# A change to a kernel

A Trainium2 kernel in Tile for eight cores. Each change is traced through the code before it is run; then its result is given, and at the end why.

## The inputs

From the reference program:

~~~python
D_MODEL = 1024
BATCH = 1
SEQ = 1024
DEPTH = 1
HGRN_EXPAND = 128
HGRN_HEADS = D_MODEL // HGRN_EXPAND
HGRN_DK = HGRN_EXPAND
HGRN_DV = D_MODEL // HGRN_HEADS
HGRN_K_WIDTH = HGRN_HEADS * HGRN_DK
HGRN_V_WIDTH = HGRN_HEADS * HGRN_DV
CHUNK = 64
CONV_CH = D_MODEL
CONV_K = 31
D_FF = 2816
FFN_RESIDUAL = 0.5
N_MOD = 9
EPS = 1e-6
IN_SIZES = (HGRN_K_WIDTH, HGRN_K_WIDTH, HGRN_V_WIDTH, HGRN_V_WIDTH, 2 * CONV_CH, D_MODEL, D_MODEL)
IN_WIDTH = sum(IN_SIZES)
IN_SPLITS = tuple(int(s) for s in np.cumsum(IN_SIZES)[:-1])
kernel_name = "hybrid_hgrn2_conformer_macaron_adaln"
_drawn_inputs = setup_float32
def setup_float32(seed: int = 0) -> dict:
    key = jax.random.key(0)
    ks = jax.random.split(key, 24)
    D, L = D_MODEL, DEPTH
    nrm = lambda k, shape, fan_in: jax.random.normal(k, shape, jnp.float32) * (fan_in ** -0.5)
    gain = lambda k, shape: 1.0 + 0.02 * jax.random.normal(k, shape, jnp.float32)
    small = lambda k, shape: 0.02 * jax.random.normal(k, shape, jnp.float32)
    return {
        "x": jax.random.normal(ks[0], (BATCH, SEQ, D), jnp.float32),
        "c": jax.random.normal(ks[1], (BATCH, D), jnp.float32),
        "ada_w": nrm(ks[2], (L, D, N_MOD * D), D),
        "ada_b": small(ks[3], (L, N_MOD * D)),
        "norm_ffn1": gain(ks[4], (L, D)),
        "ffn1_w_in": nrm(ks[5], (L, D, 2 * D_FF), D),
        "ffn1_w_out": nrm(ks[6], (L, D_FF, D), D_FF),
        "norm_mix": gain(ks[7], (L, D)),
        "mix_w_in": nrm(ks[8], (L, D, IN_WIDTH), D),
        "hgrn_lb": 0.1 * jax.random.normal(ks[9], (L + 1, HGRN_K_WIDTH), jnp.float32),
        "hgrn_g": gain(ks[10], (L, HGRN_V_WIDTH)),
        "hgrn_w_o": nrm(ks[11], (L, HGRN_V_WIDTH, D), HGRN_V_WIDTH),
        "conv_w": nrm(ks[12], (L, CONV_K, CONV_CH), CONV_K),
        "conv_b": small(ks[13], (L, CONV_CH)),
        "conv_ln_g": gain(ks[14], (L, CONV_CH)),
        "conv_ln_b": small(ks[15], (L, CONV_CH)),
        "conv_w_o": nrm(ks[16], (L, CONV_CH, D), CONV_CH),
        "mix_w_out": nrm(ks[17], (L, D, D), D),
        "norm_ffn2": gain(ks[18], (L, D)),
        "ffn2_w_in": nrm(ks[19], (L, D, 2 * D_FF), D),
        "ffn2_w_out": nrm(ks[20], (L, D_FF, D), D_FF),
        "norm_final": gain(ks[21], (D,)),
    }
def setup_float32(seed=0):
    import zlib
    import numpy as np
    out = dict(_drawn_inputs(seed))
    spreads = {}
    factors = {'norm_ffn1': 6.824,
     'norm_mix': 7.402,
     'hgrn_lb': 8.0,
     'hgrn_g': 24.258,
     'conv_b': 64.0,
     'conv_ln_g': 64.0,
     'conv_ln_b': 64.0,
     'norm_ffn2': 25.134,
     'norm_final': 7.779}
    for name, (base, spread) in spreads.items():
        noise = np.random.default_rng([zlib.crc32(name.encode()), seed]).standard_normal(out[name].shape)
        drawn = base * np.exp(spread * noise) if base else spread * noise
        out[name] = __import__('jax').numpy.asarray(drawn.astype(out[name].dtype))
    for name, factor in factors.items():
        out[name] = (out[name] * factor).astype(out[name].dtype)
    return out
def setup_inputs():
    return {k: jnp.asarray(v).astype(jnp.bfloat16) for k, v in setup_float32(0).items()}
~~~

## The kernel

This version passes the check below. Parts that the changes do not touch are left out, as marked.

~~~python
from concourse import mybir
from concourse.masks import make_identity
from concourse.replica_groups import get_cc_xor_peer_info
ACT = mybir.ActivationFunctionType
ALU = mybir.AluOpType
BF = mybir.dt.bfloat16
F32 = mybir.dt.float32
GROUPS = [list(range(8))]
P = 128
EPS = 1e-6
LB_FLOOR = 4.5e-5
CORES = ("core_a", "core_b", "hbm")
RING = 18
NB2 = 7
def input_shard_spec():
    return {
        "x": (None, ("core_a", "core_b"), None),
        "ffn1_w_out": (None, "hbm", None),
        "hgrn_lb": (None, CORES),
        "hgrn_g": (None, CORES),
        "conv_w": (None, None, CORES),
        "conv_b": (None, CORES),
    }
def kernel(tc, ins, outs):
    nc = tc.nc
    sync, act, dve, pool, pe = nc.sync, nc.scalar, nc.vector, nc.gpsimd, nc.tensor
    pid = sync.partition_id()
# ... lines 28 to 30 left out
    def after(i, dep):
        tc.add_manual_dep(i.ins, dep.ins.name, sync_dep, reason="keep the queue free for an exchange")
    def wdma(out, src, gate=None):
        i = sync.dma_start(out=out, in_=src)
        if gate is not None:
            after(i, gate)
        stream.append(i)
        if len(stream) > 3:
            tc.add_manual_dep(i.ins, stream[-4].ins.name, sync_dep, reason="bounded weight queue")
        return i
# ... lines 41 to 46 left out
    ):
        def mm(name="mm"):
            return pp.tile([P, 512], F32, name=name, tag="mm", bufs=4)
        def tp(name="tp"):
            return pp.tile([P, 8, P], BF, name=name, tag="tp", bufs=2)
        def slot(shape, name):
            t = rp.tile([P, 2048], BF, name=name, tag="w")
            v = t[:]
            if len(shape) == 2:
                return v.rearrange("p (a b) -> p a b", a=shape[0])
            return v.rearrange("p (a b c) -> p a b c", a=shape[0], b=shape[1])
        adaw = ins["ada_w"]
        crow = cp.tile([16, P], BF, name="crow")
        act.dma_start(out=crow[0:8, :], in_=ins["c"][0].rearrange("(k p) -> k p", p=P))
        act.dma_start(out=crow[8:16, :], in_=ins["norm_ffn1"][0].rearrange("(k p) -> k p", p=P))
        arow = cp.tile([72, P], BF, name="arow")
        act.dma_start(out=arow[:], in_=ins["ada_b"][0].rearrange("(k p) -> k p", p=P))
        a1 = wp.tile([P, 8, 256], BF, name="a1", tag="f4", bufs=8)
        sync.dma_start(out=a1[:], in_=adaw[0, :, _ds(pid * 256, 256)].rearrange("(k p) c -> p k c", p=P))
        xt = cp.tile([P, 2, 1024], BF, name="xt")
        sync.dma_start(out=xt[:, 0, :], in_=ins["x"][0, _ds(par * P, P), :])
        sync.dma_start(out=xt[:, 1, :], in_=ins["x"][0, _ds(P - par * P, P), :])
        epst = cp.tile([P, 1], F32, name="epst")
        dve.memset(epst[:], EPS)
        warm = cp.tile([P, 1], F32, name="warm")
        act.activation(warm[:], epst[:], ACT.Silu)
        mhalf = cp.tile([P, 1], F32, name="mhalf")
        dve.memset(mhalf[:], -0.5)
        ident = cp.tile([P, P], BF, name="ident")
        make_identity(nc, ident[:])
        cs32 = cp.tile([P, 8], F32, name="cs32")
        cs = cp.tile([P, 8, 2], BF, name="cs")
# ... lines 79 to 84 left out
        nf1_ = cp.tile([P, 8], F32, name="nf1")
        dve.tensor_copy(nf1_[:], cps[:, 0, 8:16])
        nf1 = nf1_[:]
        adab = cp.tile([P, 72], F32, name="adab")
# ... lines 89 to 91 left out
        modT = cp.tile([P, 72], F32, name="modT")
        modb = cp.tile([P, 72], BF, name="modb")
        modl = cp.tile([P, 72], BF, name="modl")
        def modulation(wt, n, base, nm):
            ps = mm("modps")
            for i in range(n):
                for k in range(8):
                    pe.matmul(ps[:, 2 * i : 2 * i + 2], lhsT=wt(k)[:, i * P : (i + 1) * P], rhs=cs[:, k, :],
                              start=(k == 0), stop=(k == 7))
            mine = cp.tile([P, n], F32, name=nm + "mine")
            last = dve.tensor_reduce(out=mine[:], in_=ps[:, 0 : 2 * n].rearrange("p (n t) -> p n t", t=2), op=ALU.add, axis=mybir.AxisListType.X)
            every = cp.tile([P, 8, n], F32, name=nm + "every")
            with tc.collective(replica_groups=GROUPS, shared_outs=[every[:]], sems=1) as cc:
                inc = cc.remote_dma_broadcast_einops(every[:], mine[:], remote_sem=cc.sems[0], repeat="R p f -> S p R f")
                cc.wait_inc(cc.sems[0], inc, acquire=[every[:]])
            w = 8 * n
            dve.tensor_add(modT[:, base : base + w], every[:].rearrange("p r f -> p (r f)"), adab[:, base : base + w])
            return last
        def split_mod(lo, hi):
            dve.tensor_copy(modb[:, lo:hi], modT[:, lo:hi])
            dve.tensor_sub(modl[:, lo:hi], modT[:, lo:hi], modb[:, lo:hi])
        m1_sent = modulation(lambda k: a1[:, k], 2, 0, "m1")
        def scale_of(j, g, nm):
            a = cp.tile([P, 8], F32, name=nm)
            dve.scalar_tensor_tensor(out=a[:], in0=modT[:, 8 * j : 8 * j + 8], scalar=1.0, in1=g, op0=ALU.add, op1=ALU.mult)
            return a
        def square_sum(xin, acc):
            junk = wp.tile([P, 1024], BF, name="junk", tag="b2", bufs=NB2)
            return act.activation(junk[:, 0 : xin.shape[-1]], xin, ACT.Square, scale=1.0 / 32, accum_out=acc)
        def spread(cols, n, nm):
            hi = cp.tile([P, n], BF, name=nm + "h")
            lo = cp.tile([P, n], BF, name=nm + "l")
# ... lines 124 to 126 left out
            for c0 in range(0, n, 4):
                ps = mm(nm)
                for c in range(c0, min(n, c0 + 4)):
                    for t, v in enumerate((hi, lo)):
                        pe.matmul(ps[:, (c - c0) * P : (c - c0 + 1) * P], lhsT=v[:, c : c + 1].to_broadcast([P, P]), rhs=ident[:], start=(t == 0), stop=(t == 1))
                res.append(ps)
            return res
        def rms_halves(halves, nm):
            ss = cp.tile([P, 2], F32, name=nm + "ss")
            for i, hv in enumerate(halves):
                square_sum(hv, ss[:, i : i + 1])
            rs = cp.tile([P, 1], F32, name=nm + "rs")
            dve.tensor_scalar(out=rs[:], in0=ss[:, 1:2], scalar1=ss[:, 0:1], scalar2=EPS, op0=ALU.add, op1=ALU.add)
            pool.tensor_tensor(out=rs[:], in0=rs[:], in1=mhalf[:], op=ALU.pow)
            return rs[:]
        def to_hT(tiles, a, j_sh, outs_, nm):
            n = len(tiles)
            ts = [pp.tile([P, 4, n, P], BF, name="hT" + nm, tag="tp", bufs=2) for _ in range(2)]
            for i, (xin, rs) in enumerate(tiles):
                xn = wp.tile([P, 1024], BF, name="xn", tag="b2", bufs=NB2)
                for h in range(2):
                    dve.tensor_scalar(out=xn[:, h * 512 : h * 512 + 512], in0=xin[:, h * 512 : h * 512 + 512], scalar1=rs, scalar2=None, op0=ALU.mult)
                for k in range(8):
                    pe.transpose(ts[k // 4][:, k % 4, i, :], xn[:, k * P : (k + 1) * P], ident[:])
            for k in range(8):
                sh = modT[:, 8 * j_sh + k : 8 * j_sh + k + 1]
                t = ts[k // 4][:, k % 4].rearrange("p n t -> p (n t)")
                if k >= 4:
                    act.activation(outs_(k), t, ACT.Identity, bias=sh, scale=a[:, k : k + 1])
                else:
                    dve.tensor_scalar(out=outs_(k), in0=t, scalar1=a[:, k : k + 1], scalar2=sh, op0=ALU.mult, op1=ALU.add)
        rs_x = []
        for i in range(2):
            rs = cp.tile([P, 1], F32, name=f"rsx{i}")
# ... lines 161 to 167 left out
        h1 = wp.tile([P, 8, 256], BF, name="h1", tag="f4", bufs=8)
        to_hT([(xt[:, i, :], rs_x[i]) for i in range(2)], A1, 0, lambda k: h1[:, k, :], "1")
        prow = cp.tile([35, P], BF, name="prow")
        prm = cp.tile([P, 35], F32, name="prm")
        wrow = cp.tile([31, P], BF, name="wrow")
        cbrow = cp.tile([1, P], BF, name="cbrow")
        wrow4 = cp.tile([31, 4, 4, 32], BF, name="wrow4")
        cbrow4 = cp.tile([1, 4, 4, 32], BF, name="cbrow4")
        gfin = cp.tile([P, 1024], BF, name="gfin")
        def late_params():
            for n, key in enumerate(("norm_mix", "norm_ffn2", "conv_ln_g", "conv_ln_b")):
                sync.dma_start(out=prow[8 * n : 8 + 8 * n, :], in_=ins[key][0].rearrange("(k p) -> k p", p=P))
            sync.dma_start(out=prow[32:33, :], in_=ins["hgrn_g"][:, :])
            sync.dma_start(out=prow[33:35, :], in_=ins["hgrn_lb"][:, :])
            sync.dma_start(out=wrow[:], in_=ins["conv_w"][0])
            sync.dma_start(out=cbrow[:], in_=ins["conv_b"][:, :])
        nmix, nf2, lng, lnb = (prm[:, 8 * n : 8 + 8 * n] for n in range(4))
        hg = prm[:, 32:33]
        ones = cp.tile([P, P], BF, name="ones")
        after(pool.memset(ones[:], 1.0 / 1024), rs_last)
        ones128 = cp.tile([P, P], BF, name="ones128")
        pool.memset(ones128[:], 1.0 / 128)
        cmask = cp.tile([P, P], BF, name="cmask")
# ... lines 191 to 193 left out
        smask = cp.tile([P, 8, P], F32, name="smask")
        pool.memset(smask[:], 1.0)
        pool.memset(smask[:, :, 0:1], 0.0)
        attS = cp.tile([P, 8, P], BF, name="attS")
        pool.memset(attS[:], 0.0)
        ux = cp.tile([P, 4, 8 + 256], BF, name="ux")
        after(pool.memset(ux[:, :, 0:8], 0.0), rs_last)
        onerow = cp.tile([1, 256], BF, name="onerow")
        pool.memset(onerow[:], 1.0)
        flip = cp.tile([31, 31], BF, name="flip")
# ... lines 204 to 206 left out
        i32 = cp.tile([P, 32], BF, name="i32")
# ... lines 208 to 210 left out
        taps = cp.tile([P, 4, 36], F32, name="taps")
        pool.memset(taps[:], 0.0)
        cd = wp.tile([P, 4, 36, 32], BF, name="cd")
        def conv_matrices():
            pps = tp("pps")
            pe.transpose(pps[:, 0, 0:35], prow[:], ident[0:35, 0:35])
            after(dve.tensor_copy(prm[:], pps[:, 0, 0:35]), last_g)
            for src, dst, n in ((wrow, wrow4, 31), (cbrow, cbrow4, 1)):
                after(dve.tensor_copy(dst[:], src[:].rearrange("k (g c) -> k g c", g=4).unsqueeze(2).to_broadcast([n, 4, 4, 32])), last_g)
            tps = pp.tile([P, 512], F32, name="tps", tag="tp", bufs=2)
            for g in range(4):
                pe.matmul(tps[:, 31 * g : 31 * g + 31], lhsT=wrow4[:, g].rearrange("k p c -> k (p c)"),
                          rhs=flip[:], start=True, stop=True)
            for p in range(4):
                dve.tensor_scalar(out=taps[32 * p : 32 * p + 32, :, p : p + 31],
                                      in0=tps[32 * p : 32 * p + 32, 0:124].rearrange("p (g j) -> p g j", g=4),
                                      scalar1=0.5, scalar2=None, op0=ALU.mult)
            for g in range(4):
                dve.tensor_tensor(out=cd[:, g], in0=taps[:, g, :].unsqueeze(2).to_broadcast([P, 36, 32]),
                                  in1=i32[:].unsqueeze(1).to_broadcast([P, 36, 32]), op=ALU.mult)
        def gate_rows(j, scale, nm):
            g = cp.tile([P, 1024], BF, name=nm)
            for h in range(2):
                ps = mm(nm)
                for k in range(4):
                    q = 8 * j + 4 * h + k
                    for n, part_ in enumerate((modb, modl)):
                        pe.matmul(ps[:, k * P : (k + 1) * P], lhsT=part_[:, q : q + 1].to_broadcast([P, P]), rhs=ident[:], start=(n == 0), stop=(n == 1))
                act.activation(g[:, h * 512 : (h + 1) * 512], ps[:], ACT.Copy, scale=scale)
            return g
        w1 = ins["ffn1_w_in"]
        gT = wp.tile([P, 11, 256], BF, name="gT", tag="gT")
        a2 = wp.tile([P, 8, P], BF, name="a2", tag="b2", bufs=NB2)
        a3 = [wp.tile([P, 4, 768], BF, name="a3", tag="hl", bufs=2) for _ in range(2)]
        for g in range(6):
            fw = 256 if g < 5 else 128
            sl = []
            for s in range(2):
                t = rp.tile([P, 2048], BF, name=f"w1_{g}_{s}", tag="w")
# ... lines 250 to 260 left out
            for f in range(fw // P):
# ... lines 262 to 266 left out
                sa = wp.tile([P, 256], F32, name="sa", tag="b2", bufs=NB2)
                act.activation(sa[:], ps[:, 0:256], ACT.Silu)
                dve_last = dve.tensor_tensor(out=gT[:, 2 * g + f, :], in0=sa[:], in1=ps[:, 256:512], op=ALU.mult)
                if g == 0 and f == 0:
                    last_g = dve_last
            if g == 1:
                modulation(lambda k: a2[:, k], 1, 16, "m2")
                split_mod(16, 24)
            if g == 2:
                conv_matrices()
            if g == 4:
                gr1 = gate_rows(2, 0.5, "gr1")
        scaled = []
        def load_rows(src, nchunk, nm):
            res = []
            for c in range(0, nchunk, 2):
                v = slot((2, 1024), f"{nm}{c}")
                wdma(v, src[c * P : (c + 2) * P, :].rearrange("(a p) b -> p a b", p=P))
                res += [v[:, 0, :], v[:, 1, :]]
            return res
        def scaled_out_weights(src, nchunk, gate, nm, wait=None, eng=dve, spare=0):
            res = []
            for c in range(0, nchunk, 2):
                n = min(2, nchunk - c)
                if c < 2 * spare:
                    t = wp.tile([P, 2048], BF, name=f"{nm}{c}", tag="f4", bufs=8)
                else:
                    t = rp.tile([P, 2048], BF, name=f"{nm}{c}", tag="w")
                v = t[:, 0 : n * 1024].rearrange("p (a b) -> p a b", a=n)
                wdma(v, src[c * P : (c + n) * P, :].rearrange("(a p) b -> p a b", p=P), gate=wait if c == 0 else None)
                for a in range(n):
                    if gate is not None:
                        scaled.append(eng.tensor_tensor(out=v[:, a, :], in0=v[:, a, :], in1=gate[:], op=ALU.mult))
                    res.append(v[:, a, :])
            return res
        wo1 = scaled_out_weights(ins["ffn1_w_out"][0], 11, gr1, "wo1")
        for i in range(2):
            wdma(a3[i][:], adaw[0, 512 * i : 512 * i + 512, _ds(pid * 768 + 3072, 768)].rearrange("(k p) c -> p k c", p=P))
        wm = ins["mix_w_in"]
        wgs = {}
        def load_gates(c):
            for kh in range(2):
                v = slot((4, 512), f"wg{c}{kh}")
                wdma(v, wm[0, kh * 512 : (kh + 1) * 512, 6144 + c * 512 : 6656 + c * 512].rearrange("(k p) c -> p k c", p=P))
                wgs[c, kh] = v
        wmix = {}
        def load_mix(pair, gate=None):
            v = slot((2, 8, P), "wm" + pair[0])
            for n, key in enumerate(pair):
                off = {"q": 0, "f": 1024, "i": 2048, "og": 3072, "ua": 4096, "ub": 5120}[key]
                wdma(v[:, n], wm[0, :, _ds(pid * P + off, P)].rearrange("(k p) c -> p k c", p=P), gate=gate if n == 0 else None)
                wmix[key] = v[:, n]
        load_gates(0)
        load_gates(1)
        load_mix(("f", "q"))
        load_mix(("ub", "ua"))
        part = wp.tile([P, 1024], BF, name="part", tag="b2", bufs=NB2)
        recv = wp.tile([P, 1024], BF, name="recv", tag="b2", bufs=NB2)
        po = [mm("po1"), mm("po1")]
        for c in range(11):
            for h in range(2):
                pe.matmul(po[h][:], lhsT=gT[:, c, 128:256], rhs=wo1[c][:, h * 512 : h * 512 + 512], start=(c == 0), stop=(c == 10))
        modulation(lambda k: a3[k // 4][:, k % 4], 6, 24, "m3")
        split_mod(24, 72)
        act.activation(part[:, 0:512], po[0][:], ACT.Copy)
        dve.tensor_copy(part[:, 512:1024], po[1][:])
        with tc.collective(replica_groups=GROUPS, shared_outs=[recv[:]], sems=1, stream="pair") as cc:
            for arm in tc.SwitchCoreId([mybir.EngineType.Pool], n=128):
                peer = get_cc_xor_peer_info(arm.logical, 1, node_id_4=arm.node_id_4)
                cc.remote_dma(recv[:], part[:], remote_sem=cc.sems[0], pid=peer.peer_pid,
                              routing_id=peer.peer_routing_id, dma_engine_mask=peer.peer_dma_mask)
            cc.wait_inc(cc.sems[0], 16, acquire=[recv[:]])
        po = [mm("po2"), mm("po2")]
        for h in range(2):
            pe.matmul(po[h][:], lhsT=ident[:], rhs=xt[:, 0, h * 512 : h * 512 + 512], start=True, stop=False)
            for c in range(11):
                pe.matmul(po[h][:], lhsT=gT[:, c, 0:128], rhs=wo1[c][:, h * 512 : h * 512 + 512], start=False, stop=(c == 10))
        x1 = wp.tile([P, 1024], F32, name="x1", tag="f4", bufs=8)
        for h in range(2):
            dve.tensor_tensor(out=x1[:, h * 512 : h * 512 + 512], in0=po[h][:], in1=recv[:, h * 512 : h * 512 + 512], op=ALU.add)
        A2 = scale_of(4, nmix, "A2")
        A3 = scale_of(7, nf2, "A3")
        h2 = wp.tile([P, 8, P], BF, name="h2", tag="b2", bufs=NB2)
        rs1 = rms_halves([x1[:, 0:512], x1[:, 512:1024]], "r1")
        to_hT([(x1, rs1)], A2, 3, lambda k: h2[:, k, :], "2")
        hall = [wp.tile([P, 8, 4, P], BF, name="hall", tag="hl", bufs=2) for _ in range(2)]
        with tc.collective(replica_groups=GROUPS, shared_outs=[t[:] for t in hall], sems=2) as cc:
            for i in range(2):
                inc = cc.remote_dma_broadcast_einops(hall[i][:], h2[:, 4 * i : 4 * i + 4, :], remote_sem=cc.sems[i], repeat="R p k t -> S p R k t")
            for i in range(2):
                cc.wait_inc(cc.sems[i], inc, acquire=[hall[i][:]])
        tg = wp.tile([P, 2048], BF, name="tg", tag="f4", bufs=8)
        def merge_gate(c):
            ps = mm("gg")
            for k in range(8):
                pe.matmul(ps[:], lhsT=h2[:, k, :], rhs=wgs[c, k // 4][:, k % 4, :], start=(k == 0), stop=(k == 7))
            act.activation(tg[:, c * 512 : (c + 1) * 512], ps[:], ACT.Tanh, scale=0.5)
        gr2 = gate_rows(5, 0.5, "gr2")
        gr3 = gate_rows(8, 0.5, "gr3")
        merge_gate(0)
        merge_gate(1)
        first_proj = []
        hg2 = cp.tile([P, 1], F32, name="hg2")
        dve.tensor_scalar(out=hg2[:], in0=hg, scalar1=0.5, scalar2=None, op0=ALU.mult)
        def proj_part(ps, key, h, i):
            for k in range(4):
                first_proj.append(pe.matmul(ps[:], lhsT=wmix[key][:, 4 * i + k, :], rhs=hall[i][:, 4 * h : 4 * h + 4, k, :],
                                            start=(i == 0 and k == 0), stop=(i == 1 and k == 3)))
        def proj(key, h):
            if (key, h) in early:
                return early[key, h]
            ps = mm("pj" + key)
            for i in range(2):
                proj_part(ps, key, h, i)
            return ps
# ... lines 382 to 385 left out
        def W(name, dt=BF, tag=None):
            return wp.tile([P, 1024], dt, name=name, tag="b2" if dt == BF else "f4", bufs=NB2 if dt == BF else 8)
        def own(name):
            return wp.tile([P, 1024], BF, name=name)
        H = lambda t, h: t[:, h * 512 : (h + 1) * 512]
        lbs = cp.tile([P, 8], F32, name="lbs")
# ... lines 392 to 403 left out
        kk = own("kk")
        dve.tensor_scalar(out=kk[:], in0=th[:], scalar1=lbs[:, 3:4], scalar2=lbs[:, 2:3], op0=ALU.mult, op1=ALU.add)
        b = W("b", F32)
        dve.tensor_tensor_scan(out=b[:], data0=smask[:].rearrange("p a b -> p (a b)"), data1=lf[:], initial=0.0, op0=ALU.mult, op1=ALU.add)
        load_mix(("i", "og"), gate=first_proj[0])
        load_gates(2)
        load_gates(3)
        def gated(key, out):
            for h in range(2):
                ps = proj(key, h)
                t = wp.tile([P, 512], F32, name="tg" + key, tag="b2", bufs=NB2)
                act.activation(t[:], ps[:], ACT.Tanh, scale=0.5)
                dve.scalar_tensor_tensor(out=H(out, h), in0=t[:], scalar=1.0, in1=ps[:], op0=ALU.add, op1=ALU.mult)
# ... lines 417 to 421 left out
        u4 = wp.tile([P, 4, 256], BF, name="u4", tag="b2", bufs=NB2)
# ... lines 423 to 428 left out
        vt = wp.tile([P, 8, P], BF, name="vt")
# ... lines 430 to 435 left out
        def E(name):
            return wp.tile([P, 1024], BF, name=name, tag="he", bufs=3)
        def X(name):
            return wp.tile([P, 1024], BF, name=name, tag="hx", bufs=6)
        def rel(L, at, nm, eng):
            n = 1024 // L
            bv = b[:].rearrange("p (n l) -> p n l", l=L)
            d = wp.tile([P, 1024], F32, name=nm, tag="f4", bufs=8)
            dv = d[:].rearrange("p (n l) -> p n l", l=L)
            ref = bv[:, :, at : at + 1].to_broadcast([P, n, L])
            eng.tensor_tensor(out=dv, in0=bv, in1=ref, op=ALU.subtract)
            return d, dv
# ... lines 448 to 452 left out
        dd, _ = rel(16, 7, "dD", dve)
# ... lines 454 to 461 left out
        att = [pp.tile([P, 512], F32, name="att", tag="hg", bufs=2) for _ in range(2)]
        A = lambda c: att[c // 4][:, (c % 4) * P : (c % 4 + 1) * P]
# ... lines 464 to 489 left out
        dec = cp.tile([P, 8], F32, name="dec")
# ... lines 491 to 496 left out
        khT = wp.tile([P, 8, P], BF, name="khT", tag="he", bufs=3)
        act.activation(khT[:], khp[:], ACT.Copy)
        U = [pp.tile([P, 512], F32, name="U", tag="hg", bufs=2) for _ in range(2)]
        for c in range(7):
            pe.matmul(U[c // 4][:, (c % 4) * P : (c % 4 + 1) * P], lhsT=khT[:, c, :], rhs=vt[:, c, :], start=True, stop=True)
        S = wp.tile([P, 8, P], F32, name="S", tag="f4", bufs=8)
        Sb = wp.tile([P, 8, P], BF, name="Sb", tag="he", bufs=3)
# ... lines 504 to 512 left out
        og = own("og")
        gated("og", og)
        yo = wp.tile([P, 2, 1024], BF, name="yo", tag="gT")
        yc, oA = yo[:, 0, :], yo[:, 1, :]
        ycv = yc.rearrange("c (n r) -> c r n", r=4)
        for g in range(4):
            py = (pp.tile([P, 512], F32, name="cv", tag="tp", bufs=2) if g < 2 else mm("cv"))[:, 0:256]
# ... lines 520 to 528 left out
        yall = wp.tile([P, 8, P], BF, name="yall", tag="hx", bufs=6)
        oall = wp.tile([P, 8, P], BF, name="oall", tag="hx", bufs=6)
        def a2a(dst, src, stream_=None):
            with tc.collective(replica_groups=GROUPS, shared_outs=[dst[:]], sems=1, stream=stream_) as cc:
                inc = cc.remote_dma_broadcast_einops(dst[:], src, remote_sem=cc.sems[0], rearrange="R p S f -> S p R f")
                cc.wait_inc(cc.sems[0], inc, acquire=[dst[:]])
        a2a(yall, yc.rearrange("p (s t) -> p s t", s=8), "conv")
        wco = load_rows(ins["conv_w_o"][0], 8, "wco")
        wmo = load_rows(ins["mix_w_out"][0], 8, "wmo")
        who = []
        for i in range(2):
            t = wp.tile([P, 4, 1024], BF, name="who", tag="hl", bufs=2)
            for n in range(2):
                r0 = 512 * i + 256 * n
                wdma(t[:, 2 * n : 2 * n + 2, :], ins["hgrn_w_o"][0, r0 : r0 + 256, :].rearrange("(a p) b -> p a b", p=P))
            who += [t[:, n, :] for n in range(4)]
        ET = mybir.EngineType
        with tc.manual_schedule(engines={ET.PE, ET.DVE, ET.Activation, ET.Pool}):
            oq = W("oq", F32)
            sqs = []
            for h in range(2):
# ... lines 550 to 555 left out
                sq = wp.tile([P, 512], BF, name="sq", tag="hx", bufs=6)
# ... lines 557 to 559 left out
            hrs = [cp.tile([P, 4], F32, name=f"hrs{h}") for h in range(2)]
            for h in range(2):
                hms = pp.tile([P, 512], F32, name="hms", tag="hg", bufs=2)
                for c in range(4):
                    pe.matmul(hms[:, c : c + 1], lhsT=sqs[h][:, c * P : (c + 1) * P], rhs=ones128[:, 0:1], start=True, stop=True)
                dve.tensor_scalar(out=hrs[h][:], in0=hms[:, 0:4], scalar1=EPS, scalar2=None, op0=ALU.add)
                pool.tensor_tensor(out=hrs[h][:], in0=hrs[h][:], in1=mhalf[:].to_broadcast([P, 4]), op=ALU.pow)
            merge_gate(2)
            ysq = wp.tile([P, 8, P], BF, name="ysq", tag="b2", bufs=NB2)
# ... lines 569 to 573 left out
            lst = pp.tile([P, 512], F32, name="lst", tag="hg", bufs=2)
# ... lines 575 to 577 left out
            lm = cp.tile([P, 2], F32, name="lm")
            dve.tensor_copy(lm[:, 0:1], lst[:, 0:1])
            lv = cp.tile([P, 1], F32, name="lv")
# ... lines 581 to 586 left out
            yz = wp.tile([P, 8, P], F32, name="yz", tag="f4", bufs=8)
            ys = wp.tile([P, 8, P], BF, name="ys", tag="b2", bufs=NB2)
            for h in range(2):
# ... lines 590 to 592 left out
                for c in range(4 * h, 4 * h + 4):
                    act.activation(ys[:, c, :], yz[:, c, :], ACT.Silu, bias=lnb[:, c : c + 1], scale=lng[:, c : c + 1])
            ya = [mm("ya"), mm("ya")]
            for c in range(8):
                for h in range(2):
                    pe.matmul(ya[h][:], lhsT=oall[:, c, :], rhs=who[c][:, h * 512 : h * 512 + 512], start=(c == 0), stop=(c == 7))
            for c in range(8):
                dve.tensor_tensor(out=wmo[c], in0=wmo[c], in1=gr2[:], op=ALU.mult)
            mg = W("mg", F32)
            for h in range(2):
                dve.scalar_tensor_tensor(out=H(mg, h), in0=H(tg, h), scalar=1.0, in1=ya[h][:], op0=ALU.add, op1=ALU.mult)
            yb = [mm("yb"), mm("yb")]
            mb = W("mb", F32)
            mgb = W("mgb")
            mts = [tp("mt"), tp("mt")]
            mT = wp.tile([P, 8, P], BF, name="mT", tag="b2", bufs=NB2)
            for h in range(2):
                for c in range(8):
                    pe.matmul(yb[h][:], lhsT=ys[:, c, :], rhs=wco[c][:, h * 512 : h * 512 + 512], start=(c == 0), stop=(c == 7))
                dve.scalar_tensor_tensor(out=H(mb, h), in0=tg[:, 1024 + h * 512 : 1536 + h * 512], scalar=1.0, in1=yb[h][:], op0=ALU.add, op1=ALU.mult)
                dve.tensor_tensor(out=H(mgb, h), in0=H(mb, h), in1=H(mg, h), op=ALU.add)
            pm = [mm("pm"), mm("pm")]
            for q in range(2):
                for k in range(4):
                    pe.transpose(mts[q][:, k, :], mgb[:, (4 * q + k) * P : (4 * q + k + 1) * P], ident[:])
                act.activation(mT[:, 4 * q : 4 * q + 4, :], mts[q][:, 0:4, :], ACT.Copy)
            for cs_, hs in (((0, 1, 2, 3), (0, 1)), ((4, 5, 6, 7), (0,)), ((4, 5, 6, 7), (1,))):
                for h in hs:
                    for c in cs_:
                        pe.matmul(pm[h][:], lhsT=mT[:, c, :], rhs=wmo[c][:, h * 512 : h * 512 + 512], start=(c == 0), stop=(c == 7))
            x2 = W("x2", F32)
            for h in range(2):
                dve.tensor_tensor(out=H(x2, h), in0=pm[h][:], in1=H(x1, h), op=ALU.add)
        h3 = wp.tile([P, 8, P], BF, name="h3", tag="b2", bufs=NB2)
        rs2 = rms_halves([H(x2, 0), H(x2, 1)], "r2")
        to_hT([(x2, rs2)], A3, 6, lambda k: h3[:, k, :], "3")
        w2 = ins["ffn2_w_in"]
        g2T = wp.tile([P, 22, P], BF, name="g2T", tag="gT")
        for g in range(6):
            fw = 512 if g < 5 else 256
            pss = []
            for s in range(2):
                sl = []
                kper = 2048 // fw
                for k0_ in range(0, 8, kper):
                    v = slot((kper, fw), f"w2_{g}_{s}_{k0_}")
                    lo = s * 2816 + g * 512
                    wdma(v, w2[0, k0_ * P : (k0_ + kper) * P, lo : lo + fw].rearrange("(k p) c -> p k c", p=P), gate=oA_last if (g, s, k0_) == (0, 0, 0) else None)
                    sl.append(v)
                pss.append(sl)
            nf = fw // P
            ps = [mm("f2"), mm("f2")]
            for f in range(nf):
                for s in range(2):
# ... lines 647 to 649 left out
            sa = wp.tile([P, 512], F32, name="sa2", tag="b2", bufs=NB2)
            act.activation(sa[:, 0:fw], ps[0][:, 0:fw], ACT.Silu)
            dve.tensor_tensor(out=g2T[:, 4 * g : 4 * g + nf, :], in0=sa[:, 0:fw].rearrange("p (f t) -> p f t", f=nf),
                              in1=ps[1][:, 0:fw].rearrange("p (f t) -> p f t", f=nf), op=ALU.mult)
        wo2 = scaled_out_weights(ins["ffn2_w_out"][0], 22, gr3, "wo2", spare=4)
        sync.dma_start(out=gfin[:], in_=ins["norm_final"][:].unsqueeze(0).to_broadcast([P, 1024]))
        po = [mm("po3"), mm("po3")]
        for h in range(2):
            for c in range(22):
                pe.matmul(po[h][:], lhsT=g2T[:, c, :], rhs=wo2[c][:, h * 512 : h * 512 + 512], start=(c == 0), stop=(c == 21))
        x3 = W("x3", F32, "tS")
        for h in range(2):
            dve.tensor_tensor(out=H(x3, h), in0=po[h][:], in1=H(x2, h), op=ALU.add)
        rs3 = rms_halves([H(x3, 0), H(x3, 1)], "r3")
        xg = W("xg", F32)
        xo = W("xo", BF)
        for h in range(2):
            dve.tensor_tensor(out=H(xg, h), in0=H(x3, h), in1=H(gfin, h), op=ALU.mult)
        dve.tensor_scalar(out=H(xo, 0), in0=H(xg, 0), scalar1=rs3, scalar2=None, op0=ALU.mult)
        act.activation(H(xo, 1), H(xg, 1), ACT.Copy, scale=rs3)
        xall = [wp.tile([P, 4, 1024], BF, name="xall", tag="hl", bufs=2) for _ in range(2)]
        for r in range(1, 8):
# ... lines 672 to 685 left out
        for r in range(1, 8):
            (act if r % 2 == 0 else sync).dma_start(out=outs[0][0, r * P : (r + 1) * P, :], in_=xall[r // 4][:, r % 4, :])
def _ds(start, size):
    import concourse.bass as bass
    return bass.ds(start, size)
~~~

## The check

Each version is built for the chip and then run in the instruction-level simulator with its race detector on. The run must end, and the outputs must be finite and agree with the reference within bounds. A version can fail by a data race, a semaphore race, a deadlock, NaN or inf, wrong values, a read of memory that it has not written, or a refusal by the build. The simulator fills memory that was never written with NaN and refuses most reads of bytes that still belong to an earlier tile. Tile gives a tile its slot at its first write; tiles of one tag take their slots in the order in which the code first writes them, while other ready work may be reordered; a deadlock over slots is found when the kernel is built.

## Change 1, to the kernel above

~~~diff
--- before.py
+++ after.py
@@ -12,6 +12,7 @@
 CORES = ("core_a", "core_b", "hbm")
 RING = 18
 NB2 = 7
+W2_EARLY = 4
 def input_shard_spec():
     return {
         "x": (None, ("core_a", "core_b"), None),
@@ -92,12 +93,14 @@
         modT = cp.tile([P, 72], F32, name="modT")
         modb = cp.tile([P, 72], BF, name="modb")
         modl = cp.tile([P, 72], BF, name="modl")
-        def modulation(wt, n, base, nm):
+        def matvec(wt, n):
             ps = mm("modps")
             for i in range(n):
                 for k in range(8):
                     pe.matmul(ps[:, 2 * i : 2 * i + 2], lhsT=wt(k)[:, i * P : (i + 1) * P], rhs=cs[:, k, :],
                               start=(k == 0), stop=(k == 7))
+            return ps
+        def modulation(ps, n, base, nm):
             mine = cp.tile([P, n], F32, name=nm + "mine")
             last = dve.tensor_reduce(out=mine[:], in_=ps[:, 0 : 2 * n].rearrange("p (n t) -> p n t", t=2), op=ALU.add, axis=mybir.AxisListType.X)
             every = cp.tile([P, 8, n], F32, name=nm + "every")
@@ -110,7 +113,7 @@
         def split_mod(lo, hi):
             dve.tensor_copy(modb[:, lo:hi], modT[:, lo:hi])
             dve.tensor_sub(modl[:, lo:hi], modT[:, lo:hi], modb[:, lo:hi])
-        m1_sent = modulation(lambda k: a1[:, k], 2, 0, "m1")
+        m1_sent = modulation(matvec(lambda k: a1[:, k], 2), 2, 0, "m1")
         def scale_of(j, g, nm):
             a = cp.tile([P, 8], F32, name=nm)
             dve.scalar_tensor_tensor(out=a[:], in0=modT[:, 8 * j : 8 * j + 8], scalar=1.0, in1=g, op0=ALU.add, op1=ALU.mult)
@@ -131,14 +134,6 @@
                         pe.matmul(ps[:, (c - c0) * P : (c - c0 + 1) * P], lhsT=v[:, c : c + 1].to_broadcast([P, P]), rhs=ident[:], start=(t == 0), stop=(t == 1))
                 res.append(ps)
             return res
-        def rms_halves(halves, nm):
-            ss = cp.tile([P, 2], F32, name=nm + "ss")
-            for i, hv in enumerate(halves):
-                square_sum(hv, ss[:, i : i + 1])
-            rs = cp.tile([P, 1], F32, name=nm + "rs")
-            dve.tensor_scalar(out=rs[:], in0=ss[:, 1:2], scalar1=ss[:, 0:1], scalar2=EPS, op0=ALU.add, op1=ALU.add)
-            pool.tensor_tensor(out=rs[:], in0=rs[:], in1=mhalf[:], op=ALU.pow)
-            return rs[:]
         def to_hT(tiles, a, j_sh, outs_, nm):
             n = len(tiles)
             ts = [pp.tile([P, 4, n, P], BF, name="hT" + nm, tag="tp", bufs=2) for _ in range(2)]
@@ -151,6 +146,37 @@
             for k in range(8):
                 sh = modT[:, 8 * j_sh + k : 8 * j_sh + k + 1]
                 t = ts[k // 4][:, k % 4].rearrange("p n t -> p (n t)")
+                if k >= 4:
+                    act.activation(outs_(k), t, ACT.Identity, bias=sh, scale=a[:, k : k + 1])
+                else:
+                    dve.tensor_scalar(out=outs_(k), in0=t, scalar1=a[:, k : k + 1], scalar2=sh, op0=ALU.mult, op1=ALU.add)
+        PIECES = ((0, 512), (512, 768), (768, 1024))
+        def out_pieces(nm):
+            h = [mm(nm), mm(nm)]
+            return [h[0][:], h[1][:, 0:256], h[1][:, 256:512]]
+        def residual_rms(x, ps, res, nm, copy):
+            ss = cp.tile([P, 4], F32, name=nm + "ss")
+            for n, (a, b_) in enumerate(PIECES):
+                dve.tensor_tensor(out=x[:, a:b_], in0=ps[n], in1=res[:, a:b_], op=ALU.add)
+                square_sum(x[:, a:b_], ss[:, n : n + 1])
+                if n == 1:
+                    dve.tensor_scalar(out=ss[:, 3:4], in0=ss[:, 1:2], scalar1=ss[:, 0:1], scalar2=EPS, op0=ALU.add, op1=ALU.add)
+                copy(a, b_)
+            rs = cp.tile([P, 1], F32, name=nm + "rs")
+            dve.tensor_add(ss[:, 3:4], ss[:, 3:4], ss[:, 2:3])
+            pool.tensor_tensor(out=rs[:], in0=ss[:, 3:4], in1=mhalf[:], op=ALU.pow)
+            return rs[:]
+        def norm_hT(x, ps, res, a, j_sh, outs_, nm):
+            xb = wp.tile([P, 1024], BF, name="xb", tag="b2", bufs=NB2)
+            rs = residual_rms(x, ps, res, "r" + nm, lambda lo, hi: dve.tensor_copy(xb[:, lo:hi], x[:, lo:hi]))
+            dg = cp.tile([P, P], BF, name="dg" + nm)
+            dve.tensor_scalar(out=dg[:], in0=ident[:], scalar1=rs, scalar2=None, op0=ALU.mult)
+            ts = [pp.tile([P, 4, P], F32, name="hT" + nm, tag="tp", bufs=2) for _ in range(2)]
+            for k in (0, 4, 1, 5, 2, 6, 3, 7):
+                pe.matmul(ts[k // 4][:, k % 4, :], lhsT=xb[:, k * P : (k + 1) * P], rhs=dg[:], start=True, stop=True)
+            for k in (0, 4, 1, 5, 2, 6, 3, 7):
+                sh = modT[:, 8 * j_sh + k : 8 * j_sh + k + 1]
+                t = ts[k // 4][:, k % 4]
                 if k >= 4:
                     act.activation(outs_(k), t, ACT.Identity, bias=sh, scale=a[:, k : k + 1])
                 else:
@@ -241,7 +267,7 @@
         w1 = ins["ffn1_w_in"]
         gT = wp.tile([P, 11, 256], BF, name="gT", tag="gT")
         a2 = wp.tile([P, 8, P], BF, name="a2", tag="b2", bufs=NB2)
-        a3 = [wp.tile([P, 4, 768], BF, name="a3", tag="hl", bufs=2) for _ in range(2)]
+        a3 = [wp.tile([P, 8, 512 if i else 256], BF, name="a3", tag="hl", bufs=2) for i in range(2)]
         for g in range(6):
             fw = 256 if g < 5 else 128
             sl = []
@@ -270,13 +296,12 @@
                 if g == 0 and f == 0:
                     last_g = dve_last
             if g == 1:
-                modulation(lambda k: a2[:, k], 1, 16, "m2")
+                modulation(matvec(lambda k: a2[:, k], 1), 1, 16, "m2")
                 split_mod(16, 24)
             if g == 2:
                 conv_matrices()
             if g == 4:
                 gr1 = gate_rows(2, 0.5, "gr1")
-        scaled = []
         def load_rows(src, nchunk, nm):
             res = []
             for c in range(0, nchunk, 2):
@@ -284,7 +309,7 @@
                 wdma(v, src[c * P : (c + 2) * P, :].rearrange("(a p) b -> p a b", p=P))
                 res += [v[:, 0, :], v[:, 1, :]]
             return res
-        def scaled_out_weights(src, nchunk, gate, nm, wait=None, eng=dve, spare=0):
+        def scaled_out_weights(src, nchunk, gate, nm, wait=None, on_pool=(), spare=0):
             res = []
             for c in range(0, nchunk, 2):
                 n = min(2, nchunk - c)
@@ -296,12 +321,14 @@
                 wdma(v, src[c * P : (c + n) * P, :].rearrange("(a p) b -> p a b", p=P), gate=wait if c == 0 else None)
                 for a in range(n):
                     if gate is not None:
-                        scaled.append(eng.tensor_tensor(out=v[:, a, :], in0=v[:, a, :], in1=gate[:], op=ALU.mult))
+                        e = pool if c + a in on_pool else dve
+                        e.tensor_tensor(out=v[:, a, :], in0=v[:, a, :], in1=gate[:], op=ALU.mult)
                     res.append(v[:, a, :])
             return res
-        wo1 = scaled_out_weights(ins["ffn1_w_out"][0], 11, gr1, "wo1")
+        wo1 = scaled_out_weights(ins["ffn1_w_out"][0], 11, gr1, "wo1", on_pool=(7, 10))
         for i in range(2):
-            wdma(a3[i][:], adaw[0, 512 * i : 512 * i + 512, _ds(pid * 768 + 3072, 768)].rearrange("(k p) c -> p k c", p=P))
+            w = 512 if i else 256
+            wdma(a3[i][:], adaw[0, :, _ds(pid * w + (5120 if i else 3072), w)].rearrange("(k p) c -> p k c", p=P))
         wm = ins["mix_w_in"]
         wgs = {}
         def load_gates(c):
@@ -317,17 +344,14 @@
                 wdma(v[:, n], wm[0, :, _ds(pid * P + off, P)].rearrange("(k p) c -> p k c", p=P), gate=gate if n == 0 else None)
                 wmix[key] = v[:, n]
         load_gates(0)
-        load_gates(1)
         load_mix(("f", "q"))
-        load_mix(("ub", "ua"))
         part = wp.tile([P, 1024], BF, name="part", tag="b2", bufs=NB2)
         recv = wp.tile([P, 1024], BF, name="recv", tag="b2", bufs=NB2)
         po = [mm("po1"), mm("po1")]
         for c in range(11):
             for h in range(2):
                 pe.matmul(po[h][:], lhsT=gT[:, c, 128:256], rhs=wo1[c][:, h * 512 : h * 512 + 512], start=(c == 0), stop=(c == 10))
-        modulation(lambda k: a3[k // 4][:, k % 4], 6, 24, "m3")
-        split_mod(24, 72)
+        modulation(matvec(lambda k: a3[0][:, k], 2), 2, 24, "m3")
         act.activation(part[:, 0:512], po[0][:], ACT.Copy)
         dve.tensor_copy(part[:, 512:1024], po[1][:])
         with tc.collective(replica_groups=GROUPS, shared_outs=[recv[:]], sems=1, stream="pair") as cc:
@@ -336,19 +360,21 @@
                 cc.remote_dma(recv[:], part[:], remote_sem=cc.sems[0], pid=peer.peer_pid,
                               routing_id=peer.peer_routing_id, dma_engine_mask=peer.peer_dma_mask)
             cc.wait_inc(cc.sems[0], 16, acquire=[recv[:]])
-        po = [mm("po2"), mm("po2")]
+        po = out_pieces("po2")
+        for ps, (lo, hi) in zip(po, PIECES):
+            for c in range(11):
+                pe.matmul(ps, lhsT=gT[:, c, 0:128], rhs=wo1[c][:, lo:hi], start=(c == 0), stop=(c == 10))
+        m3b_ps = matvec(lambda k: a3[1][:, k], 4)
+        rx = wp.tile([P, 1024], F32, name="rx", tag="f4", bufs=8)
         for h in range(2):
-            pe.matmul(po[h][:], lhsT=ident[:], rhs=xt[:, 0, h * 512 : h * 512 + 512], start=True, stop=False)
-            for c in range(11):
-                pe.matmul(po[h][:], lhsT=gT[:, c, 0:128], rhs=wo1[c][:, h * 512 : h * 512 + 512], start=False, stop=(c == 10))
+            dve.tensor_tensor(out=rx[:, h * 512 : h * 512 + 512], in0=recv[:, h * 512 : h * 512 + 512], in1=xt[:, 0, h * 512 : h * 512 + 512], op=ALU.add)
         x1 = wp.tile([P, 1024], F32, name="x1", tag="f4", bufs=8)
-        for h in range(2):
-            dve.tensor_tensor(out=x1[:, h * 512 : h * 512 + 512], in0=po[h][:], in1=recv[:, h * 512 : h * 512 + 512], op=ALU.add)
         A2 = scale_of(4, nmix, "A2")
+        h2 = wp.tile([P, 8, P], BF, name="h2", tag="b2", bufs=NB2)
+        norm_hT(x1, po, rx, A2, 3, lambda k: h2[:, k, :], "2")
+        modulation(m3b_ps, 4, 40, "m4")
+        split_mod(40, 72)
         A3 = scale_of(7, nf2, "A3")
-        h2 = wp.tile([P, 8, P], BF, name="h2", tag="b2", bufs=NB2)
-        rs1 = rms_halves([x1[:, 0:512], x1[:, 512:1024]], "r1")
-        to_hT([(x1, rs1)], A2, 3, lambda k: h2[:, k, :], "2")
         hall = [wp.tile([P, 8, 4, P], BF, name="hall", tag="hl", bufs=2) for _ in range(2)]
         with tc.collective(replica_groups=GROUPS, shared_outs=[t[:] for t in hall], sems=2) as cc:
             for i in range(2):
@@ -361,10 +387,8 @@
             for k in range(8):
                 pe.matmul(ps[:], lhsT=h2[:, k, :], rhs=wgs[c, k // 4][:, k % 4, :], start=(k == 0), stop=(k == 7))
             act.activation(tg[:, c * 512 : (c + 1) * 512], ps[:], ACT.Tanh, scale=0.5)
+        merge_gate(0)
         gr2 = gate_rows(5, 0.5, "gr2")
-        gr3 = gate_rows(8, 0.5, "gr3")
-        merge_gate(0)
-        merge_gate(1)
         first_proj = []
         hg2 = cp.tile([P, 1], F32, name="hg2")
         dve.tensor_scalar(out=hg2[:], in0=hg, scalar1=0.5, scalar2=None, op0=ALU.mult)
@@ -405,7 +429,9 @@
         dve.tensor_scalar(out=kk[:], in0=th[:], scalar1=lbs[:, 3:4], scalar2=lbs[:, 2:3], op0=ALU.mult, op1=ALU.add)
         b = W("b", F32)
         dve.tensor_tensor_scan(out=b[:], data0=smask[:].rearrange("p a b -> p (a b)"), data1=lf[:], initial=0.0, op0=ALU.mult, op1=ALU.add)
-        load_mix(("i", "og"), gate=first_proj[0])
+        load_mix(("ub", "ua"), gate=first_proj[0])
+        load_mix(("i", "og"))
+        load_gates(1)
         load_gates(2)
         load_gates(3)
         def gated(key, out):
@@ -533,8 +559,23 @@
                 inc = cc.remote_dma_broadcast_einops(dst[:], src, remote_sem=cc.sems[0], rearrange="R p S f -> S p R f")
                 cc.wait_inc(cc.sems[0], inc, acquire=[dst[:]])
         a2a(yall, yc.rearrange("p (s t) -> p s t", s=8), "conv")
+        w2 = ins["ffn2_w_in"]
+        w2_list = [(g, sd, k0_) for g in range(6) for sd in range(2) for k0_ in range(0, 8, 4 if g < 5 else 8)]
+        w2s = {}
+        def load_w2(n, gate=None):
+            for g, sd, k0_ in w2_list[len(w2s) : len(w2s) + n]:
+                fw = 512 if g < 5 else 256
+                kper = 2048 // fw
+                v = slot((kper, fw), f"w2_{g}_{sd}_{k0_}")
+                lo = sd * 2816 + g * 512
+                wdma(v, w2[0, k0_ * P : (k0_ + kper) * P, lo : lo + fw].rearrange("(k p) c -> p k c", p=P), gate=gate)
+                gate = None
+                w2s[g, sd, k0_] = v
         wco = load_rows(ins["conv_w_o"][0], 8, "wco")
         wmo = load_rows(ins["mix_w_out"][0], 8, "wmo")
+        for c in range(8):
+            (pool if c % 2 else dve).tensor_tensor(out=wmo[c], in0=wmo[c], in1=gr2[:], op=ALU.mult)
+        load_w2(2)
         who = []
         for i in range(2):
             t = wp.tile([P, 4, 1024], BF, name="who", tag="hl", bufs=2)
@@ -542,6 +583,7 @@
                 r0 = 512 * i + 256 * n
                 wdma(t[:, 2 * n : 2 * n + 2, :], ins["hgrn_w_o"][0, r0 : r0 + 256, :].rearrange("(a p) b -> p a b", p=P))
             who += [t[:, n, :] for n in range(4)]
+        load_w2(2)
         ET = mybir.EngineType
         with tc.manual_schedule(engines={ET.PE, ET.DVE, ET.Activation, ET.Pool}):
             oq = W("oq", F32)
@@ -564,6 +606,7 @@
                     pe.matmul(hms[:, c : c + 1], lhsT=sqs[h][:, c * P : (c + 1) * P], rhs=ones128[:, 0:1], start=True, stop=True)
                 dve.tensor_scalar(out=hrs[h][:], in0=hms[:, 0:4], scalar1=EPS, scalar2=None, op0=ALU.add)
                 pool.tensor_tensor(out=hrs[h][:], in0=hrs[h][:], in1=mhalf[:].to_broadcast([P, 4]), op=ALU.pow)
+            merge_gate(1)
             merge_gate(2)
             ysq = wp.tile([P, 8, P], BF, name="ysq", tag="b2", bufs=NB2)
             dve.tensor_tensor(out=ysq[:], in0=yall[:], in1=yall[:], op=ALU.mult)
@@ -596,8 +639,6 @@
             for c in range(8):
                 for h in range(2):
                     pe.matmul(ya[h][:], lhsT=oall[:, c, :], rhs=who[c][:, h * 512 : h * 512 + 512], start=(c == 0), stop=(c == 7))
-            for c in range(8):
-                dve.tensor_tensor(out=wmo[c], in0=wmo[c], in1=gr2[:], op=ALU.mult)
             mg = W("mg", F32)
             for h in range(2):
                 dve.scalar_tensor_tensor(out=H(mg, h), in0=H(tg, h), scalar=1.0, in1=ya[h][:], op0=ALU.add, op1=ALU.mult)
@@ -606,40 +647,47 @@
             mgb = W("mgb")
             mts = [tp("mt"), tp("mt")]
             mT = wp.tile([P, 8, P], BF, name="mT", tag="b2", bufs=NB2)
-            for h in range(2):
-                for c in range(8):
+            pm = [mm("pm")[:], mm("pm")[:, 0:256], mm("pm")[:, 0:256]]
+            def proj_b(h, cs_):
+                for c in cs_:
                     pe.matmul(yb[h][:], lhsT=ys[:, c, :], rhs=wco[c][:, h * 512 : h * 512 + 512], start=(c == 0), stop=(c == 7))
+            def merge_half(h):
                 dve.scalar_tensor_tensor(out=H(mb, h), in0=tg[:, 1024 + h * 512 : 1536 + h * 512], scalar=1.0, in1=yb[h][:], op0=ALU.add, op1=ALU.mult)
                 dve.tensor_tensor(out=H(mgb, h), in0=H(mb, h), in1=H(mg, h), op=ALU.add)
-            pm = [mm("pm"), mm("pm")]
-            for q in range(2):
+            def to_mT(q):
                 for k in range(4):
                     pe.transpose(mts[q][:, k, :], mgb[:, (4 * q + k) * P : (4 * q + k + 1) * P], ident[:])
                 act.activation(mT[:, 4 * q : 4 * q + 4, :], mts[q][:, 0:4, :], ACT.Copy)
-            for cs_, hs in (((0, 1, 2, 3), (0, 1)), ((4, 5, 6, 7), (0,)), ((4, 5, 6, 7), (1,))):
-                for h in hs:
-                    for c in cs_:
-                        pe.matmul(pm[h][:], lhsT=mT[:, c, :], rhs=wmo[c][:, h * 512 : h * 512 + 512], start=(c == 0), stop=(c == 7))
+            def proj_m(n, cs_):
+                lo, hi = PIECES[n]
+                for c in cs_:
+                    pe.matmul(pm[n], lhsT=mT[:, c, :], rhs=wmo[c][:, lo:hi], start=(c == 0), stop=(c == 7))
+            proj_b(0, range(8))
+            merge_half(0)
+            proj_b(1, range(6))
+            to_mT(0)
+            proj_b(1, range(6, 8))
+            merge_half(1)
+            proj_m(0, range(4))
+            proj_m(1, range(4))
+            to_mT(1)
+            proj_m(2, range(4))
+            for n in range(3):
+                proj_m(n, range(4, 8))
             x2 = W("x2", F32)
-            for h in range(2):
-                dve.tensor_tensor(out=H(x2, h), in0=pm[h][:], in1=H(x1, h), op=ALU.add)
+            gr3 = gate_rows(8, 0.5, "gr3")
         h3 = wp.tile([P, 8, P], BF, name="h3", tag="b2", bufs=NB2)
-        rs2 = rms_halves([H(x2, 0), H(x2, 1)], "r2")
-        to_hT([(x2, rs2)], A3, 6, lambda k: h3[:, k, :], "3")
-        w2 = ins["ffn2_w_in"]
+        norm_hT(x2, pm, x1, A3, 6, lambda k: h3[:, k, :], "3")
         g2T = wp.tile([P, 22, P], BF, name="g2T", tag="gT")
         for g in range(6):
             fw = 512 if g < 5 else 256
+            kper = 2048 // fw
             pss = []
-            for s in range(2):
-                sl = []
-                kper = 2048 // fw
+            for sd in range(2):
                 for k0_ in range(0, 8, kper):
-                    v = slot((kper, fw), f"w2_{g}_{s}_{k0_}")
-                    lo = s * 2816 + g * 512
-                    wdma(v, w2[0, k0_ * P : (k0_ + kper) * P, lo : lo + fw].rearrange("(k p) c -> p k c", p=P), gate=oA_last if (g, s, k0_) == (0, 0, 0) else None)
-                    sl.append(v)
-                pss.append(sl)
+                    if (g, sd, k0_) not in w2s:
+                        load_w2(1, gate=oA_last if len(w2s) == W2_EARLY else None)
+                pss.append([w2s[g, sd, k0_] for k0_ in range(0, 8, kper)])
             nf = fw // P
             ps = [mm("f2"), mm("f2")]
             for f in range(nf):
@@ -653,18 +701,14 @@
                               in1=ps[1][:, 0:fw].rearrange("p (f t) -> p f t", f=nf), op=ALU.mult)
         wo2 = scaled_out_weights(ins["ffn2_w_out"][0], 22, gr3, "wo2", spare=4)
         sync.dma_start(out=gfin[:], in_=ins["norm_final"][:].unsqueeze(0).to_broadcast([P, 1024]))
-        po = [mm("po3"), mm("po3")]
-        for h in range(2):
+        po = out_pieces("po3")
+        for ps, (lo, hi) in zip(po, PIECES):
             for c in range(22):
-                pe.matmul(po[h][:], lhsT=g2T[:, c, :], rhs=wo2[c][:, h * 512 : h * 512 + 512], start=(c == 0), stop=(c == 21))
+                pe.matmul(ps, lhsT=g2T[:, c, :], rhs=wo2[c][:, lo:hi], start=(c == 0), stop=(c == 21))
         x3 = W("x3", F32, "tS")
-        for h in range(2):
-            dve.tensor_tensor(out=H(x3, h), in0=po[h][:], in1=H(x2, h), op=ALU.add)
-        rs3 = rms_halves([H(x3, 0), H(x3, 1)], "r3")
         xg = W("xg", F32)
         xo = W("xo", BF)
-        for h in range(2):
-            dve.tensor_tensor(out=H(xg, h), in0=H(x3, h), in1=H(gfin, h), op=ALU.mult)
+        rs3 = residual_rms(x3, po, x2, "r3", lambda lo, hi: dve.tensor_tensor(out=xg[:, lo:hi], in0=x3[:, lo:hi], in1=gfin[:, lo:hi], op=ALU.mult))
         dve.tensor_scalar(out=H(xo, 0), in0=H(xg, 0), scalar1=rs3, scalar2=None, op0=ALU.mult)
         act.activation(H(xo, 1), H(xg, 1), ACT.Copy, scale=rs3)
         xall = [wp.tile([P, 4, 1024], BF, name="xall", tag="hl", bufs=2) for _ in range(2)]
~~~

### Trace

1. The hunks, in order.
   - `W2_EARLY = 4`.
   - `modulation` is split into `matvec` (one "mm" bank) and a combine that takes `ps`.
   - `rms_halves` goes. `PIECES`, `out_pieces`, `residual_rms` and `norm_hT` come (tags "mm", "b2", "tp", plus small `cp` tiles).
   - `a3` becomes [P,8,256] and [P,8,512] in tag "hl".
   - `scaled` goes, and some weight scaling moves to Pool.
   - The "m3" modulation is cut into m3 (n=2, base 24) and m4 (n=4, base 40).
   - `po2` has three pieces, and `rx` (tag "f4") holds recv plus xt.
   - `merge_gate(1)`, `gr3`, `load_gates(1)` and `load_mix(("ub","ua"))` move later.
   - Four `ffn2_w_in` slots (tag "w") load early. `wmo` is scaled before the manual block.
   - The projections in the manual block are reordered, with three `pm` banks.
   - `po3` has three pieces, and the final norm uses `residual_rms`.

2. Modulation columns. m3 loads `_ds(pid * w + 3072, 256)`, and 3072/128 = 24. Eight cores of two columns fill 24..39. The second load is at 5120, which is 40·128. Eight cores of four columns fill 40..71.
   `every[:].rearrange("p r f -> p (r f)")` has width 16, then 32, matching `w = 8 * n`. `matvec` indexes `a3[0][:, k]` with k 0..7, and i·128 stays under 256 or 512. All columns close.

3. Who reads modT before it is written? A2 is `scale_of(4, ...)`, columns 32..39, and the shift j=3 is 24..31; both come from m3. A3 (56..63) and j=6 (48..55) come from m4, and A3 now follows `modulation(m3b_ps, 4, 40, "m4")`.
   `split_mod` now covers 40..71 only. The printed `gate_rows` calls use j=2, 5 and 8, which are 16..23, 40..47 and 64..71. Each is split before its first use.

4. Tag "hl" has two slots of 8 KiB per partition (8·512·2 bytes, the same as `hall`). The order is a3[0], a3[1], hall[0], hall[1], who, xall. Could hall[1] wait for an a3[1] that is never released? a3[1]'s last reader is `m3b_ps = matvec(...)`, issued before `norm_hT`, and it needs only its DMA and one "mm" bank. No cycle.

5. "mm" banks around FFN1, four slots: po1 takes two, m3's modps the third, po2's first tile the fourth. po2's second tile waits for a release. m3's reduce or the `part` copies give one, and neither needs po2. m3b's bank comes next in the same way and is freed by m4's `tensor_reduce`. Nothing waits backward.

6. `out_pieces` puts pieces 1 and 2 in one bank. Does piece 2's start flag destroy piece 1's sum? The Trainium skill's PSUM page says `first_mm` clears bits over the whole bank and not data, and that two open groups cannot both use it.
   The loop `for ps, (lo, hi) in zip(po, PIECES): for c in range(11)` closes piece 1 at c=10 before piece 2 starts at c=0, and PE runs matmuls in order. The data of piece 1 survives. DVE reads it after both are traced, so same-bank tracking orders that read after PE's writes. The same holds for `po3` with 22 chunks.

7. In the manual block the `pm` groups do interleave: `proj_m(0, range(4))`, `proj_m(1, range(4))`, later `range(4, 8)`. Sharing a bank would lose sums here. `pm = [mm("pm")[:], mm("pm")[:, 0:256], mm("pm")[:, 0:256]]` makes three tiles, hence three banks. Starts occur at c==0 once per bank. Column ranges 512, 256 and 256 match `PIECES`.

8. Slots in that block: ya takes two banks and yb two. pm0 and pm1 follow the ya banks, freed by DVE's `mg`. pm2 follows yb0, freed by `merge_half(0)`. gr3's first bank follows yb1, freed by `merge_half(1)`. Its second bank can be its own first one after ACT's copy, because slots come from a free pool.
   In engine order, PE runs proj_b(0), six of proj_b(1), to_mT(0), two more of proj_b(1), proj_m 0 and 1, to_mT(1), proj_m 2, then the tails. DVE runs mg, half 0, half 1. ACT runs the Silus, mT 0, mT 1, gr3.
   Half 1 needs the last two proj_b matmuls, which wait in PE order only on to_mT(0), and that needs half 0. No loop. The transposes write `mts`, in tag "tp", a different bank from the open yb[1].

9. `norm_hT`: out[f,t] = sum over p of xb[p,f]·dg[p,t], with dg = diag(rs), gives xb[t,f]·rs[t]. That is the scaled transpose. Both operands are bf16 and the output is F32, [P,4,P] = 2 KiB, one bank. Each matmul has start and stop, so no group spans another's clear.
   k<4 is read by DVE from ts[0] and k≥4 by ACT from ts[1], which are different banks. rs is rounded to bf16, a relative error of about 2^-9 to 2^-8 per token. This is a small scale error next to the bf16 rounding of xb and h2. The bounds are not printed; wrong values remain a slight risk.

10. `residual_rms`: Square with scale 1/32 sums x²/1024 over 512, 256 and 256 columns into ss 0..2. At n==1 the line writes ss3 = ss1+ss0+EPS, after both squares. Then `tensor_add` adds ss2. All four columns are written before being read. Each DVE add takes one PSUM and one SBUF input. Pool's pow reads SBUF only. For x1, rx = recv + xt replaces the removed identity matmul, so the residual is still counted once.

11. New Pool multiplies: `wo1` chunks 7 and 10, and odd `wmo` rows, are bf16 SBUF with SBUF gates. The Trainium skill bars Pool from PSUM only, so these are legal. wmo's scaling stands after `load_rows(... "wmo")` and after gr2, and before `proj_m`. The old scaling loop was removed, so nothing is scaled twice. Pool waits only on DMA and gr2, neither of which needs a later Pool operation.

12. Ring "w", 18 slots. At the early loads the tiles not read until the manual block or later are wgs1..3 (6), wco 4, wmo 4 and w2 4, exactly 18. ub/ua and i/og may still be held when the third and fourth w2 tiles arrive. Could that lock?
   Those are released by projections traced earlier, such as `gated("og", og)`, which need nothing from w2 or who. The first two w2 loads stand ahead of who with 14+2+2 = 18, so who is not held by the ring; its "hl" slots wait only for the projections' reads of hall. The stream chain points backward only.

13. Load keys: w2_list has 4 entries per group for g<5 and 2 for g=5. Two calls of `load_w2(2)` give g=0 complete. At g=1, `len(w2s) == W2_EARLY` gates on oA_last once. Each later miss loads exactly the next list entry, because loop and list order agree. `kper` is set before lines 647 to 649, which are left out.

14. Moved `ub`/`ua`: wmix["ub"] exists only after `load_mix(("ub","ua"), gate=first_proj[0])`. The `early` lines (382 to 385) are left out; which keys they project cannot be read. The printed uses before that load concern `th` and `lf`, the f path, and the f/q load still precedes them. The printed lines show no read ahead of the load.

15. Tags "b2" and "f4": xb replaces xn, the junk tiles are short-lived, and h2 is first written after them. rx is one f4 tile freed before the HGRN tiles. merge_gate(1) writes tg 512..1023 before `mg` reads it. Spare f4 use at the end is unchanged in order: wo2 spares, x3, xg. SBUF growth is two 256-byte `dg` tiles and a few columns.

16. Weighing: no certain fault. The riskiest new accesses are the interleaved `pm` sums and the exact 18-slot ring. The first closes by three separate `mm("pm")` tiles, the second by the earlier release of ub/ua and i/og. Remaining doubt is bf16 rs and the left-out `early` lines. The forecast is a pass.

Verdict before the run: it passes the check (chance of passing: 83 in 100).

### Result

The version passed the check.

## Why change 1 passed

A near version was refused by the build:

~~~text
ValueError: I-879: Engine Pool is invalid for TensorScalarPtr instruction. Must be DVE. A scalar_tensor_tensor runs only on the Vector engine (DVE), and the compiler refuses the program. Use nc.vector.scalar_tensor_tensor
~~~

From that version to this one (the hunks that bear on the fault; 5 others are left out):

~~~diff
--- before.py
+++ after.py
@@ -151,19 +151,19 @@
                 else:
                     dve.tensor_scalar(out=outs_(k), in0=t, scalar1=a[:, k : k + 1], scalar2=sh, op0=ALU.mult, op1=ALU.add)
-        PIECES = (((0, 512),), ((0, 256), (256, 512)))
+        PIECES = ((0, 512), (512, 768), (768, 1024))
+        def out_pieces(nm):
+            h = [mm(nm), mm(nm)]
+            return [h[0][:], h[1][:, 0:256], h[1][:, 256:512]]
         def residual_rms(x, ps, res, nm, copy):
             ss = cp.tile([P, 4], F32, name=nm + "ss")
-            n = 0
-            for h in range(2):
-                for lo, hi in PIECES[h]:
-                    a, b_ = h * 512 + lo, h * 512 + hi
-                    dve.tensor_tensor(out=x[:, a:b_], in0=ps[h][:, lo:hi], in1=res[:, a:b_], op=ALU.add)
-                    square_sum(x[:, a:b_], ss[:, n : n + 1])
-                    if n == 1:
-                        dve.tensor_scalar(out=ss[:, 3:4], in0=ss[:, 1:2], scalar1=ss[:, 0:1], scalar2=EPS, op0=ALU.add, op1=ALU.add)
-                    copy(a, b_)
-                    n += 1
+            for n, (a, b_) in enumerate(PIECES):
+                dve.tensor_tensor(out=x[:, a:b_], in0=ps[n], in1=res[:, a:b_], op=ALU.add)
+                square_sum(x[:, a:b_], ss[:, n : n + 1])
+                if n == 1:
+                    dve.tensor_scalar(out=ss[:, 3:4], in0=ss[:, 1:2], scalar1=ss[:, 0:1], scalar2=EPS, op0=ALU.add, op1=ALU.add)
+                copy(a, b_)
             rs = cp.tile([P, 1], F32, name=nm + "rs")
-            pool.scalar_tensor_tensor(out=rs[:], in0=ss[:, 2:3], scalar=ss[:, 3:4], in1=mhalf[:], op0=ALU.add, op1=ALU.pow)
+            dve.tensor_add(ss[:, 3:4], ss[:, 3:4], ss[:, 2:3])
+            pool.tensor_tensor(out=rs[:], in0=ss[:, 3:4], in1=mhalf[:], op=ALU.pow)
             return rs[:]
         def norm_hT(x, ps, res, a, j_sh, outs_, nm):
~~~

The change splits the sum of squares in three, so three columns must be added and the power -0.5 taken. The near version fused the last sum and the power on Pool: `pool.scalar_tensor_tensor(out=rs[:], in0=ss[:, 2:3], scalar=ss[:, 3:4], in1=mhalf[:], op0=ALU.add, op1=ALU.pow)`. Its build stopped with "Engine Pool is invalid for TensorScalarPtr instruction. Must be DVE". The rule comes from that message: a `scalar_tensor_tensor` runs only on DVE. The operands were SBUF columns, so the PSUM bar was not the cause.

The passing version splits the step. `dve.tensor_add(ss[:, 3:4], ss[:, 3:4], ss[:, 2:3])` finishes the sum, and `pool.tensor_tensor(out=rs[:], in0=ss[:, 3:4], in1=mhalf[:], op=ALU.pow)` takes the power, the same kind of Pool instruction as in the removed `rms_halves`. Every column is written first: three squares fill 0 to 2, and the `n == 1` line fills 3 with columns 0 and 1 plus `EPS`. All other `scalar_tensor_tensor` calls printed are on `dve`.

The refusal gave no program, so the rest of the near version was not run. The passing run is a simulator run and says nothing of the chip's timing.

The trace in hindsight. Step 10 decided the refused place: it followed all four columns and put the add on DVE, the pow on Pool, but it tested memories, not the instruction form. Its "Each DVE add takes one PSUM and one SBUF input" holds for the three residual adds only: `tensor_add` reads two SBUF columns, which is also legal.

Step 11, "bars Pool from PSUM only", is false: the near message refuses an instruction form on Pool with SBUF operands, and the GPSIMD page adds a 64-bit integer refusal. Its "Pool waits only on DMA and gr2" leaves out `gr1`, which the `wo1` multiplies read; `gr1` needs no later Pool operation either.

Step 12 lists `wmo` among "tiles not read until the manual block or later"; its scaling reads and rewrites it before that block. The count of 18 stands, since `proj_m` still reads it later.

Step 3, "covers 40..71 only", overlooks that `split_mod(16, 24)` remains; its finding holds.

Step 14 rested on the left-out `early` lines, and step 9 left bf16 `rs` open; the pass settles both for the simulator.

To carry over. When a change fuses or moves arithmetic onto Pool, check that the instruction form is allowed on that engine as well as where its operands lie; here `tensor_tensor` with pow builds and `scalar_tensor_tensor` is refused.
